# A change to a kernel

A Trainium2 kernel in Tile. Each change is traced through the code before it is run; then its result is given, and at the end why.

## The inputs

From the reference program:

~~~python
D_MODEL = 1024
BATCH = 1
SEQ = 256
DEPTH = 2
GRID_W = 64
CTX_LEN = 256
HEAD_DIM = 128
N_HEADS = D_MODEL // HEAD_DIM
N_KV_HEADS = N_HEADS // 4
Q_GROUP = N_HEADS // N_KV_HEADS
Q_BLOCK = 128
ATTN_SCALE = HEAD_DIM ** -0.5
ROPE_THETA = 10000.0
ROPE_PAIRS = HEAD_DIM // 4
CONV_WIDTH = 31
CONV_CH = D_MODEL
POOL_WINDOWS = (2, 4, 8, 16)
POOL_GROUPS = len(POOL_WINDOWS)
POOL_CH = D_MODEL
POOL_GROUP_CH = POOL_CH // POOL_GROUPS
N_BRANCH = 3
D_FF = 2816
FFN_CONV_WIDTH = 3
N_MOD = 6
ATTN_W = N_HEADS * HEAD_DIM
KV_W = N_KV_HEADS * HEAD_DIM
Q_END = ATTN_W
K_END = Q_END + KV_W
V_END = K_END + KV_W
CONV_END = V_END + 2 * CONV_CH
POOL_END = CONV_END + POOL_CH
D_IN = POOL_END + N_BRANCH * D_MODEL
DEEPNORM_ALPHA = (2 * DEPTH) ** 0.25
DEEPNORM_BETA = (8 * DEPTH) ** -0.25
LN_EPS = 1e-5
RMS_EPS = 1e-6
kernel_name = "hybrid_gated_parallel_diffusion_trunk"
_drawn_inputs = setup_inputs
def setup_inputs(seed: int = 0) -> dict:
    key = jax.random.key(seed)
    ks = iter(jax.random.split(key, 32))
    def nrm(shape, scale):
        return jax.random.normal(next(ks), shape, jnp.float32) * scale
    L = DEPTH
    D = D_MODEL
    return {
        'x': nrm((BATCH, SEQ, D), 1.0),
        'c': nrm((BATCH, D), 1.0),
        'ctx': nrm((BATCH, CTX_LEN, D), 1.0),
        'c_ctx': nrm((D,), 1.0),
        'w_ada': nrm((L, D, N_MOD * D), 0.5 * D ** -0.5),
        'b_ada': nrm((L, N_MOD * D), 0.02),
        'w_in': nrm((L, D, D_IN), D ** -0.5),
        'b_in': nrm((L, D_IN), 0.02),
        'q_gain': 1.0 + nrm((L, HEAD_DIM), 0.02),
        'k_gain': 1.0 + nrm((L, HEAD_DIM), 0.02),
        'conv_dw_w': nrm((L, CONV_WIDTH, CONV_CH), CONV_WIDTH ** -0.5),
        'conv_dw_b': nrm((L, CONV_CH), 0.02),
        'conv_ln_g': 1.0 + nrm((L, CONV_CH), 0.02),
        'conv_ln_b': nrm((L, CONV_CH), 0.02),
        'conv_pw_w': nrm((L, CONV_CH, D), CONV_CH ** -0.5),
        'conv_pw_b': nrm((L, D), 0.02),
        'pool_w': nrm((L, POOL_GROUPS, POOL_GROUP_CH, POOL_GROUP_CH), POOL_GROUP_CH ** -0.5),
        'pool_scale': 1.0 + nrm((L, POOL_CH), 0.1),
        'w_out': nrm((L, D, D), DEEPNORM_BETA * D ** -0.5),
        'b_out': nrm((L, D), 0.02),
        'ln1_g': 1.0 + nrm((L, D), 0.02),
        'ln1_b': nrm((L, D), 0.02),
        'ln2_g': 1.0 + nrm((L, D), 0.02),
        'ln2_b': nrm((L, D), 0.02),
        'w_up': nrm((L, D, 2 * D_FF), D ** -0.5),
        'ffn_dw_w': nrm((L, FFN_CONV_WIDTH, D_FF), FFN_CONV_WIDTH ** -0.5),
        'ffn_dw_b': nrm((L, D_FF), 0.02),
        'w_down': nrm((L, D_FF, D), DEEPNORM_BETA * D_FF ** -0.5),
    }
def setup_inputs(seed=0):
    import zlib
    import numpy as np
    out = dict(_drawn_inputs(seed))
    spreads = {}
    factors = {'ctx': 8.0,
     'c_ctx': 4.779,
     'b_ada': 5.272,
     'b_in': 8.0,
     'q_gain': 8.0,
     'k_gain': 8.0,
     'conv_dw_b': 8.0,
     'conv_ln_g': 53.038,
     'conv_ln_b': 49.801,
     'conv_pw_b': 37.945,
     'pool_scale': 7.399,
     'b_out': 22.359,
     'ffn_dw_b': 22.582}
    for name, (base, spread) in spreads.items():
        noise = np.random.default_rng([zlib.crc32(name.encode()), seed]).standard_normal(out[name].shape)
        drawn = base * np.exp(spread * noise) if base else spread * noise
        out[name] = jnp.asarray(drawn.astype(out[name].dtype))
    for name, factor in factors.items():
        out[name] = (out[name] * factor).astype(out[name].dtype)
    return out
~~~

## The kernel

This version passes the check below.

~~~python
from contextlib import ExitStack
import concourse.bass as bass
import concourse.tile as tile
from concourse import mybir
from concourse._compat import with_exitstack
F32 = mybir.dt.float32
F32R = mybir.dt.float32r
AF = mybir.ActivationFunctionType
ALU = mybir.AluOpType
AX = mybir.AxisListType
P = 128
DEPTH = 2
D = 1024
KT = 8
SEQ = 256
NTOK = 512
NH = 8
HD = 128
DFF = 2816
FT = 22
KTAPS = 31
Q_END, K_END, V_END = 1024, 1280, 1536
CONV_END, POOL_END = 3584, 4608
ALPHA = float((2 * DEPTH) ** 0.25)
LN_EPS = 1e-5
RMS_EPS = 1e-6
WINDOWS = (2, 4, 8, 16)
CH = 1024
NW = 4
NRAW = 4
LA = 4
LS = 2
NSLOT = 62
NFF = 4
TAPS_LATER = 60
NTAPS = ((12, 6, 12, 1000), (10, 6, 10, 1000))
_VEC = [
    ("b_in", 60), ("b_ada", 48), ("dw_b", 8), ("cln_g", 8), ("cln_b", 8), ("pw_b", 8),
    ("pscale", 8), ("b_out", 8), ("ln1_g", 8), ("ln1_b", 8), ("ln2_g", 8), ("ln2_b", 8),
    ("fdw_b", 22), ("fdw_w", 66), ("dw_w", 248),
]
VOFF = {}
_o = 0
for _n, _w in _VEC:
    VOFF[_n] = _o
    _o += _w
NV = _o
_ADA = {
    (0, "mix"): ((0, 2), (0, 4), (0, 3)), (0, "ln1"): ((0, 5),), (0, "up"): ((1, 1), (1, 0)),
    (1, "ln0"): ((1, 2),), (1, "mix"): ((1, 4), (1, 3)), (1, "ln1"): ((1, 5),),
}
def _spread(main, extra):
    res, n = [], 0
    for i, x in enumerate(main):
        res.append(x)
        while n < len(extra) and n * len(main) < (i + 1) * len(extra):
            res.append(extra[n])
            n += 1
    return res
def weight_order(l):
    o = [("conv", l, j, h) for j in range(8) for h in range(2)]
    o += [("k", l, 0), ("k", l, 1), ("v", l, 0), ("v", l, 1)]
    o += [("q", l, i, h) for i in range(4) for h in range(2)]
    for i in range(4):
        o += [(n, l, 2 * i + c) for n in ("g0", "g2", "pool") for c in range(2)]
        if i:
            o += [("plw", l, i - 1)]
    o += [("g1", l, 0), ("g1", l, 1), ("plw", l, 3)]
    o += [("g1", l, c) for c in range(2, 8)]
    o += [("pw", l, c) for c in range(8)]
    ada = {ph: [("ada", a, m, k) for a, m in _ADA.get((l, ph), ()) for k in range(KT)] for ph in ("ln0", "mix", "ln1", "up")}
    conv, o = o[:4], o[4:]
    o = conv + ada["ln0"] + _spread(o, ada["mix"])
    o += [("wout", l, c) for c in range(8)]
    up = [("up", l, j, h) for j in range(FT) for h in range(2)]
    o += up[:4] + ada["ln1"] + _spread(up[4:], ada["up"])
    o += [("down", l, c, p) for c in range(8) for p in range(3)]
    return o
def full_order():
    first = [[("ad0", 0, hf, m, k) for m in (1, 0) for k in range(4)] for hf in range(2)]
    o = weight_order(0)
    conv = o[:4]
    mixed = sum(([conv[i]] + first[1][2 * i:2 * i + 2] for i in range(4)), [])
    return first[0] + mixed + [x for x in o if x not in conv] + weight_order(1)
ORDER = full_order()
def width(it):
    if it[0] == "plw":
        return 512
    if it[0] == "down":
        return (1024, 1024, 768)[it[3]]
    return 1024
OFFSET, _o = {}, 0
for _it in ORDER:
    OFFSET[_it] = _o
    _o += P * width(_it)
NWST = _o
@with_exitstack
def trunk(ctx: ExitStack, tc: tile.TileContext, xT, cT, wst, vec, brow, grow, rope, icnt, ident, out):
    nc = tc.nc
    V, A, G, PE, SP = nc.vector, nc.scalar, nc.gpsimd, nc.tensor, nc.sync
    const = ctx.enter_context(tc.tile_pool(name="const", bufs=1))
    wp = ctx.enter_context(tc.tile_pool(name="wp", bufs=NW))
    sp = ctx.enter_context(tc.tile_pool(name="sp", bufs=1))
    st = ctx.enter_context(tc.tile_pool(name="st", bufs=4))
    pmm = ctx.enter_context(tc.tile_pool(name="pmm", bufs=4, space=bass.MemoryType.PSUM))
    pax = ctx.enter_context(tc.tile_pool(name="pax", bufs=3, space=bass.MemoryType.PSUM))
    pad = ctx.enter_context(tc.tile_pool(name="pad", bufs=1, space=bass.MemoryType.PSUM))
    cnt = [0]
    def uid(name):
        cnt[0] += 1
        return f"{name}{cnt[0]}"
    def S(dt=F32, name="s"):
        return sp.tile([P, 512], dt, tag="s", name=uid(name), bufs=NSLOT)
    def mmb():
        return pmm.tile([P, 512], F32, tag="mm", name=uid("mm"))
    def aux():
        return pax.tile([P, 512], F32, tag="ax", name=uid("ax"))
    def sm(w, name, bufs=None):
        return st.tile([P, w], F32, tag=f"sm_{name}", name=uid(name), bufs=bufs)
    ID = const.tile([P, P], F32, name="ID")
    ct = const.tile([P, KT, 2], F32, name="ct")
    A.dma_start(ct, cT.rearrange("p (k s) -> p k s", s=2))
    A.dma_start(ID, ident)
    vt = [const.tile([P, NV], F32, name=f"vt{l}") for l in range(DEPTH)]
    A.dma_start(vt[0], vec[0])
    mhalf = const.tile([P, 4], F32, name="mhalf")
    V.memset(mhalf, -0.5)
    def col(l, name, j, n=1):
        o = VOFF[name] + j
        return vt[l][:, o:o + n]
    raw, split = {}, {}
    nxt = {"load": 0, "split": 0, "use": 0}
    others = [i for i, it in enumerate(ORDER) if it[0] not in ("ada", "ad0")]
    ahead = [([j for j in others if j > i] + [len(ORDER) - 1] * LS)[LS - 1] for i in range(len(ORDER))]
    def load_to(i):
        while nxt["load"] <= min(i, len(ORDER) - 1):
            it = ORDER[nxt["load"]]
            w, o = width(it), OFFSET[it]
            t = wp.tile([P, CH], F32, tag="raw", name=f"raw{nxt['load']}", bufs=NRAW)
            SP.dma_start(t[:, :w], wst[o:o + P * w].rearrange("(p c) -> p c", p=P))
            raw[it] = t
            nxt["load"] += 1
    def split_to(i):
        while nxt["split"] <= min(i, len(ORDER) - 1):
            n = nxt["split"]
            it = ORDER[n]
            nxt["split"] += 1
            load_to(n)
            if it[0] in ("ada", "ad0"):
                continue
            w = width(it)
            hi = wp.tile([P, CH], F32R, tag="hi", name=f"hi{n}")
            lo = wp.tile([P, CH], F32R, tag="lo", name=f"lo{n}")
            r = raw.pop(it)
            A.activation(hi[:, :w], r[:, :w], AF.Copy)
            V.tensor_tensor(lo[:, :w], r[:, :w], hi[:, :w].bitcast(F32), op=ALU.subtract)
            split[it] = (hi, lo)
    def take(it):
        while True:
            i = nxt["use"]
            nxt["use"] += 1
            load_to(i + LA)
            split_to(ahead[i])
            if ORDER[i] == it:
                return raw.pop(it) if it[0] == "ad0" else split.pop(it)
            ada(*ORDER[i][1:])
    def take_ada():
        while ORDER[nxt["use"]][0] == "ada":
            i = nxt["use"]
            nxt["use"] += 1
            load_to(i + LA)
            split_to(ahead[i])
            ada(*ORDER[i][1:])
    sc = const.tile([P, KT, 32], F32, name="sc")
    V.memset(sc, 0.0)
    A.activation(sc[:, :, 0:2], ct, AF.Silu)
    mods = {}
    ada_ps = {}
    def ada(l, m, k):
        w = raw.pop(("ada", l, m, k))
        if k == 0:
            ada_ps[l, m] = pad.tile([P, 256], F32, tag="ad", name=uid("ad"))
        ps = ada_ps[l, m]
        for j in range(4):
            PE.matmul(
                ps[32 * j:32 * j + 32, :], sc[:, k, :], w[:, j * 256:(j + 1) * 256], start=(k == 0), stop=(k == KT - 1),
            )
        if k == KT - 1:
            del ada_ps[l, m]
            row = sm(256, "adarow", bufs=1)
            V.tensor_copy(row, ps)
            pt = aux()
            for b in range(2):
                PE.transpose(pt[:, b * P:(b + 1) * P], row[:, b * P:(b + 1) * P], ID)
            mt = const.tile([P, KT, 2], F32, name=f"mod{l}_{m}")
            V.tensor_tensor(
                mt.rearrange("p (j b) s -> p b j s", b=2),
                pt[:, :256].rearrange("p (b j x) -> p b j x", b=2, j=4)[:, :, :, 0:2],
                col(l, "b_ada", m * 8, 8).rearrange("p (j b) -> p b j", b=2).unsqueeze(3).to_broadcast([P, 2, 4, 2]),
                op=ALU.add,
            )
            mods[l, m] = mt
    def bc2(c):
        return c.unsqueeze(2).to_broadcast([P, KT, 2])
    def mm3(ps, pairs, first=True, last=True):
        n = len(pairs)
        for i, ((lh, ll), (rh, rl)) in enumerate(pairs):
            PE.matmul(ps, lh, rh, start=(first and i == 0), stop=False)
            PE.matmul(ps, lh, rl, start=False, stop=False)
            PE.matmul(ps, ll, rh, start=False, stop=(last and i == n - 1))
    def part(hl, a, b):
        return hl[0][:, a:b], hl[1][:, a:b]
    def lo_of(src, hi, T):
        lo = S(F32R, name="lo")
        V.tensor_tensor(lo[:, :T], src[:, :T], hi[:, :T].bitcast(F32), op=ALU.subtract)
        return lo
    def hilo(src, T):
        hi = S(F32R, name="hi")
        A.activation(hi[:, :T], src[:, :T], AF.Copy)
        return hi, lo_of(src, hi, T)
    def v3(t, ns):
        return t[:, :ns * SEQ].rearrange("p (s t) -> p s t", s=ns)
    def half(s):
        return slice(s * SEQ, (s + 1) * SEQ)
    def mmB(w, src, T, ps=None, s=None):
        ps = mmb() if ps is None else ps
        a, b = (0, T) if s is None else (s * SEQ, (s + 1) * SEQ)
        mm3(ps[:, a:b], [(part(w, k * P, (k + 1) * P), part(src[k], a, b)) for k in range(len(src))])
        return ps
    class Norm:
        def __init__(self):
            self.nat, self.stats = {}, {}
        def feed(self, i, s, pair):
            a = aux()
            for tt in range(2):
                for c2 in range(2):
                    o = s * SEQ + tt * P
                    PE.transpose(a[:, tt * 256 + c2 * P:tt * 256 + (c2 + 1) * P], pair[c2][:, o:o + P], ID)
            n = S(name="nat")
            A.activation(n, a, AF.Copy)
            self.nat[i, s] = n
            for tt in range(2):
                if (s, tt) not in self.stats:
                    self.stats[s, tt] = st.tile([P, 4, 6], F32, tag="bst", name=uid("bst"), bufs=5)
                V.bn_stats(self.stats[s, tt][:, i, :], a[:, tt * 256:(tt + 1) * 256])
        def norm(self, s):
            mv = sm(4, "mv")
            for tt in range(2):
                V.bn_aggr(mv[:, 2 * tt:2 * tt + 2], self.stats[s, tt].rearrange("p a b -> p (a b)"))
            ve, rs = sm(2, "ve"), sm(2, "lrs")
            V.tensor_scalar(ve, mv.rearrange("p (t x) -> p t x", x=2)[:, :, 1], LN_EPS, None, op0=ALU.add)
            G.tensor_tensor(rs, ve, mhalf[:, :2], op=ALU.pow)
            nm = sm(2, "nm")
            V.scalar_tensor_tensor(
                nm, mv.rearrange("p (t x) -> p t x", x=2)[:, :, 0], -1.0, rs, op0=ALU.mult, op1=ALU.mult,
            )
            for i in range(4):
                n = self.nat[i, s]
                for tt in range(2):
                    if i % 2:
                        A.activation(
                            n[:, half(tt)], n[:, half(tt)], AF.Identity, scale=rs[:, tt:tt + 1], bias=nm[:, tt:tt + 1],
                        )
                    else:
                        V.tensor_scalar(
                            n[:, half(tt)], n[:, half(tt)], mv[:, 2 * tt:2 * tt + 1], rs[:, tt:tt + 1],
                            op0=ALU.subtract, op1=ALU.mult,
                        )
        def back(self, i, s):
            a = aux()
            for c2 in range(2):
                for tt in range(2):
                    o = tt * 256 + c2 * P
                    PE.transpose(a[:, c2 * 256 + tt * P:c2 * 256 + (tt + 1) * P], self.nat[i, s][:, o:o + P], ID)
            return a
    class Residual:
        def __init__(self, gmod, xres, ns):
            self.ln, self.gmod, self.xres, self.ns, self.sT = Norm(), gmod, xres, ns, {}
        def feed(self, c, ps, s):
            if c not in self.sT:
                self.sT[c] = S(name="sT")
            V.scalar_tensor_tensor(
                self.sT[c][:, half(s)], ps[:, half(s)], self.gmod[:, c, s:s + 1], self.xres[c][:, half(s)],
                op0=ALU.mult, op1=ALU.add,
            )
            if c % 2:
                self.ln.feed(c // 2, s, (self.sT[c - 1], self.sT[c]))
        def norm(self, s):
            self.ln.norm(s)
        def modulated(self, s, sA, sB, ag, ab, hs, xs, keep=True):
            for i in range(4):
                a = self.ln.back(i, s)
                for c2 in range(2):
                    c = 2 * i + c2
                    if c not in hs:
                        hs[c] = S(F32R, name="hh"), S(F32R, name="hl")
                    hh, hl = hs[c]
                    src = a[:, half(c2)]
                    A.activation(hh[:, half(s)], src, AF.Identity, scale=sA[:, c, s:s + 1], bias=sB[:, c, s:s + 1])
                    t = S(name="h32")
                    V.tensor_scalar(
                        t[:, :SEQ], src, sA[:, c, s:s + 1], sB[:, c, s:s + 1], op0=ALU.mult, op1=ALU.add,
                    )
                    V.tensor_tensor(hl[:, half(s)], t[:, :SEQ], hh[:, half(s)].bitcast(F32), op=ALU.subtract)
                    if keep:
                        if c not in xs:
                            xs[c] = S(name="xr")
                        A.activation(xs[c][:, half(s)], src, AF.Identity, scale=ag[:, c:c + 1], bias=ab[:, c:c + 1])
    def affine(l, name, shift, scale, tag):
        sA = const.tile([P, KT, 2], F32, name=f"sA{tag}")
        sB = const.tile([P, KT, 2], F32, name=f"sB{tag}")
        V.tensor_scalar(sA, scale, 1.0, None, op0=ALU.add)
        V.tensor_tensor(sB, sA, bc2(col(l, name + "_b", 0, 8)), op=ALU.mult)
        V.tensor_tensor(sB, sB, shift, op=ALU.add)
        V.tensor_tensor(sA, sA, bc2(col(l, name + "_g", 0, 8)), op=ALU.mult)
        ag = const.tile([P, KT], F32, name=f"ag{tag}")
        ab = const.tile([P, KT], F32, name=f"ab{tag}")
        V.tensor_scalar(ag, col(l, name + "_g", 0, 8), ALPHA, None, op0=ALU.mult)
        V.tensor_scalar(ab, col(l, name + "_b", 0, 8), ALPHA, None, op0=ALU.mult)
        return sA, sB, ag, ab
    xr = [S(name="x") for k in range(KT)]
    for k in range(4):
        A.dma_start(xr[k], xT[k])
    for m in range(2):
        mods[0, m] = const.tile([P, KT, 2], F32, name=f"mod0_{m}")
    one_p = const.tile([P, KT, 2], F32, name="one_p")
    hT = []
    convpre = {}
    def ad0(ps, hf, m, kk):
        w = take(("ad0", 0, hf, m, kk))
        for k2 in range(2):
            for j in range(4):
                o = k2 * 512 + j * P
                PE.matmul(
                    ps[32 * j:32 * j + 32, m * P:(m + 1) * P], sc[:, 2 * kk + k2, :], w[:, o:o + P],
                    start=(kk + k2 == 0), stop=(kk + k2 == 4),
                )
    def ad0_end(ps, hf):
        row = sm(256, "adarow", bufs=1)
        V.tensor_copy(row, ps)
        pt = aux()
        hk = slice(4 * hf, 4 * hf + 4)
        for m in (1, 0):
            PE.transpose(pt[:, m * P:(m + 1) * P], row[:, m * P:(m + 1) * P], ID)
        for m in (1, 0):
            V.tensor_tensor(
                mods[0, m][:, hk, :], pt[:, m * P:(m + 1) * P].rearrange("p (j x) -> p j x", j=4)[:, :, 0:2],
                col(0, "b_ada", m * 8 + 4 * hf, 4).unsqueeze(2).to_broadcast([P, 4, 2]), op=ALU.add,
            )
        V.tensor_scalar(one_p[:, hk, :], mods[0, 1][:, hk, :], 1.0, None, op0=ALU.add)
        for k in range(4 * hf, 4 * hf + 4):
            hi, h32 = S(F32R, name="hi"), S(name="h32")
            for s in range(2):
                sh, sl = mods[0, 0][:, k, s:s + 1], one_p[:, k, s:s + 1]
                A.activation(hi[:, half(s)], xr[k][:, half(s)], AF.Identity, scale=sl, bias=sh)
                V.tensor_scalar(h32[:, half(s)], xr[k][:, half(s)], sl, sh, op0=ALU.mult, op1=ALU.add)
            hT.append((hi, lo_of(h32, hi, NTOK)))
    def conv_half(w, ps, hf):
        mm3(
            ps, [(part(w, k * P, (k + 1) * P), part(hT[k], 0, NTOK)) for k in range(4 * hf, 4 * hf + 4)],
            first=(hf == 0), last=(hf == 1),
        )
    halves = [(m, kk) for m in (1, 0) for kk in range(4)]
    ps = pad.tile([P, 256], F32, tag="ad", name=uid("ad"))
    for m, kk in halves:
        ad0(ps, 0, m, kk)
    ad0_end(ps, 0)
    for k in range(4, 8):
        A.dma_start(xr[k], xT[k])
    A.dma_start(vt[1], vec[1])
    ps = pad.tile([P, 256], F32, tag="ad", name=uid("ad"))
    for i in range(4):
        it = ("conv", 0, i // 2, i % 2)
        convpre[it] = take(it), mmb()
        conv_half(*convpre[it], 0)
        for m, kk in halves[2 * i:2 * i + 2]:
            ad0(ps, 1, m, kk)
    ad0_end(ps, 1)
    for w, b in convpre.values():
        conv_half(w, b, 1)
    xres = None
    later = []
    for l in range(DEPTH):
        last = l == DEPTH - 1
        ns = 1 if last else 2
        T = ns * SEQ
        nt = T // P
        mixctx = ExitStack()
        mp = mixctx.enter_context(tc.tile_pool(name=f"mix{l}", bufs=1))
        gr = mp.tile([P, 4, P], F32, name="gr")
        A.dma_start(gr, grow[l:l + 1, :].to_broadcast([P, 512]).rearrange("p (a d) -> p a d", a=4))
        rt = mp.tile([P, 2, 2, P], F32, name="rt")
        A.dma_start(rt, rope.rearrange("p (a t d) -> p a t d", a=2, t=2))
        gc = mp.tile([P, 2, 2, 2, P], F32, name="gc")
        for a in range(2):
            for b in range(2):
                G.tensor_tensor(
                    gc[:, a, b], rt[:, b], gr[:, 2 * a + b:2 * a + b + 1, :].to_broadcast([P, 2, P]), op=ALU.mult,
                )
        bg = []
        def run_bg(phase):
            with tc.high_priority(offset=-TAPS_LATER):
                for _ in range(min(NTAPS[l][phase], len(bg))):
                    bg.pop(0)()
        gl, H = {}, {}
        cln = Norm()
        def taps(j):
            def first():
                H[j] = S(name="H")
                V.tensor_scalar(
                    H[j][:, :T], gl[j][:, :T], col(l, "dw_w", 15 * 8 + j), col(l, "dw_b", j), op0=ALU.mult, op1=ALU.add,
                )
            def tap(k):
                d = k - 15
                a, b = max(0, -d), min(SEQ, SEQ - d)
                h, g = v3(H[j], ns), v3(gl[j], ns)
                V.scalar_tensor_tensor(
                    h[:, :, a:b], g[:, :, a + d:b + d], col(l, "dw_w", k * 8 + j), h[:, :, a:b], op0=ALU.mult, op1=ALU.add,
                )
            fs = [first]
            for k in range(KTAPS):
                if k != 15:
                    fs.append(lambda k=k: tap(k))
            return fs
        def cfeed(j):
            for s in range(ns):
                cln.feed(j // 2, s, (H[j - 1], H[j]))
        for j in range(8):
            pa, pg = (
                convpre[it][1] if l == 0 and j < 2 else mmB(convpre.get(it) or take(it), hT, T) for it in (("conv", l, j, 0), ("conv", l, j, 1))
            )
            sg = S(name="sg")
            A.activation(sg[:, :T], pg[:, :T], AF.Sigmoid, bias=col(l, "b_in", 12 + 8 + j))
            gl[j] = S(name="gl")
            V.scalar_tensor_tensor(
                gl[j][:, :T], pa[:, :T], col(l, "b_in", 12 + j), sg[:, :T], op0=ALU.add, op1=ALU.mult,
            )
            if j % 2:
                for f0, f1 in zip(taps(j - 1), taps(j)):
                    bg += [f0, f1]
                bg.append(lambda j=j: cfeed(j))
            run_bg(0)
            if j == 1:
                while later:
                    later.pop(0)()
        def natural(its, boff, nts):
            bq = mp.tile([P, 256], F32, tag="bq", name=uid("bq"), bufs=2)
            A.dma_start(bq, brow[l:l + 1, boff:boff + 256].to_broadcast([P, 256]))
            ws = [take(it) for it in its]
            res = []
            for tp in range(nts // 2):
                ps = mmb()
                for tt in range(2):
                    t0 = (2 * tp + tt) * P
                    mm3(
                        ps[:, tt * 256:(tt + 1) * 256],
                        [(part(hT[k], t0, t0 + P), part(ws[k // 4], (k % 4) * 256, (k % 4 + 1) * 256)) for k in range(KT)],
                    )
                sb = S(name="nat")
                V.tensor_tensor(
                    sb.rearrange("p (t n) -> p t n", t=2), ps.rearrange("p (t n) -> p t n", t=2),
                    bq.unsqueeze(1).to_broadcast([P, 2, 256]), op=ALU.add,
                )
                res.append(sb)
            return res
        def sumsq(sb):
            sq = S(name="sq")
            ss = sm(4, "ss")
            for i in range(4):
                A.activation(sq[:, i * HD:(i + 1) * HD], sb[:, i * HD:(i + 1) * HD], AF.Square, accum_out=ss[:, i:i + 1])
            return ss
        def rotate(sb, tp, which):
            x4 = sb.rearrange("p (t h d) -> p t h d", t=2, h=2)
            o = S(name="rot")
            o4 = o.rearrange("p (t h d) -> p t h d", t=2, h=2)
            if tp == 0:
                cg = gc[:, which, 0].unsqueeze(2).to_broadcast([P, 2, 2, P])
                sgn = gc[:, which, 1].unsqueeze(2).to_broadcast([P, 2, 2, P])
                b = S(name="rotb")
                b4 = b.rearrange("p (t h d) -> p t h d", t=2, h=2)
                G.tensor_tensor(b4[:, :, :, 0:64], x4[:, :, :, 64:128], sgn[:, :, :, 0:64], op=ALU.mult)
                G.tensor_tensor(b4[:, :, :, 64:128], x4[:, :, :, 0:64], sgn[:, :, :, 64:128], op=ALU.mult)
                V.tensor_tensor(o4, x4, cg, op=ALU.mult)
                V.tensor_tensor(o, o, b, op=ALU.add)
            else:
                g = gr[:, 2 * which:2 * which + 1, :].to_broadcast([P, 4, P])
                V.tensor_tensor(
                    o.rearrange("p (a d) -> p a d", a=4), sb.rearrange("p (a d) -> p a d", a=4), g, op=ALU.mult,
                )
            return o
        kT = []
        knat = natural([("k", l, 0), ("k", l, 1)], 1024, 4)
        krot = []
        for tp in range(2):
            ss = sumsq(knat[tp])
            rs = sm(4, "krs")
            V.tensor_scalar(ss, ss, 1.0 / HD, RMS_EPS, op0=ALU.mult, op1=ALU.add)
            G.tensor_tensor(rs, ss, mhalf, op=ALU.pow)
            kn = S(name="kn")
            for i in range(4):
                A.activation(kn[:, i * HD:(i + 1) * HD], knat[tp][:, i * HD:(i + 1) * HD], AF.Copy, scale=rs[:, i:i + 1])
            krot.append(rotate(kn, tp, 1))
        run_bg(1)
        vnat = natural([("v", l, 0), ("v", l, 1)], 1280, 4)
        for h in range(2):
            pt = aux()
            for t in range(4):
                PE.transpose(
                    pt[:, t * P:(t + 1) * P], krot[t // 2][:, (t % 2) * 256 + h * P:(t % 2) * 256 + (h + 1) * P], ID,
                )
            kt = S(name="kT")
            A.activation(kt, pt, AF.Copy)
            kT.append(kt)
        run_bg(1)
        qT, rq = {}, {}
        def q_transpose(i, qrot):
            for h2 in range(2):
                pt = aux()
                for t in range(nt):
                    PE.transpose(
                        pt[:, t * P:(t + 1) * P], qrot[t // 2][:, (t % 2) * 256 + h2 * P:(t % 2) * 256 + (h2 + 1) * P], ID,
                    )
                qt = S(name="qT")
                A.activation(qt[:, :T], pt[:, :T], AF.Copy)
                qT[2 * i + h2] = qt
        pend = None
        for i in range(4):
            qn = natural([("q", l, i, 0), ("q", l, i, 1)], 256 * i, nt)
            qrot = []
            for tp in range(nt // 2):
                ss = sumsq(qn[tp])
                r = sm(4, "rq", bufs=9)
                V.tensor_scalar(ss, ss, HD * RMS_EPS, None, op0=ALU.add)
                G.tensor_tensor(r, ss, mhalf, op=ALU.pow)
                rq[i, tp] = r
                qrot.append(rotate(qn[tp], tp, 0))
            if pend:
                q_transpose(*pend)
            pend = (i, qrot)
            run_bg(1)
        def softmax(p, ps_s, r):
            mx, nb, rs, ri = sm(1, "mx"), sm(1, "nb"), sm(1, "rs"), sm(1, "ri")
            V.tensor_reduce(mx, ps_s, axis=AX.X, op=ALU.max, negate=True)
            V.tensor_tensor(nb, mx, r, op=ALU.mult)
            A.activation(p, ps_s, AF.Exp, scale=r, bias=nb, accum_out=rs)
            V.reciprocal(ri, rs)
            A.activation(p, p, AF.Copy, scale=ri)
        def attn_probs(h):
            kv = h // 4
            hh = h % 2
            res = {}
            for qt in range(2):
                r = rq[h // 2, 0][:, qt * 2 + hh:qt * 2 + hh + 1]
                s_ps = aux()
                PE.matmul(s_ps, qT[h][:, qt * P:(qt + 1) * P], kT[kv], start=True, stop=True)
                p = S(name="p")
                softmax(p, s_ps, r)
                res[qt] = (p, 0, (0, 1, 2, 3))
            if not last:
                s_ps = aux()
                p = S(name="p")
                for q2 in range(2):
                    PE.matmul(
                        s_ps[:, half(q2)], qT[h][:, (2 + q2) * P:(3 + q2) * P], kT[kv][:, 256:512], start=True, stop=True,
                    )
                for q2 in range(2):
                    softmax(p[:, half(q2)], s_ps[:, half(q2)], rq[h // 2, 1][:, q2 * 2 + hh:q2 * 2 + hh + 1])
                    res[2 + q2] = (p, q2 * 256, (2, 3))
            return res
        def attn_out(h, ps_):
            kv = h // 4
            pts = {}
            for qt, (p, c0, kts) in ps_.items():
                if c0 == 0:
                    t_ps = aux()
                    for kt in range(4):
                        PE.transpose(t_ps[:, kt * P:(kt + 1) * P], p[:, kt * P:(kt + 1) * P], ID)
                    pt = S(name="pT")
                    A.activation(pt, t_ps, AF.Copy)
                pts[qt] = pt
            o = aux()
            for qt, (p, c0, kts) in ps_.items():
                for n, kt in enumerate(kts):
                    PE.matmul(
                        o[:, qt * P:(qt + 1) * P],
                        vnat[kt // 2][:, (kt % 2) * 256 + kv * P:(kt % 2) * 256 + (kv + 1) * P],
                        pts[qt][:, c0 + n * P:c0 + (n + 1) * P],
                        start=(n == 0), stop=(n == len(kts) - 1),
                    )
            m = S(name="m")
            V.tensor_tensor(m[:, :T], o[:, :T], gate.pop((0, h))[:, :T], op=ALU.mult)
            mt[h] = m
        mt = {}
        gate = {}
        def gates(b, c):
            ps = mmB(take((f"g{b}", l, c)), hT, T)
            g = S(name="g")
            A.activation(g[:, :T], ps[:, :T], AF.Sigmoid, bias=col(l, "b_in", 36 + 8 * b + c))
            gate[b, c] = g
        def madd(c, src):
            V.tensor_tensor(mt[c][:, :T], mt[c][:, :T], src[:, :T], op=ALU.add)
        def pooled(g):
            w = 2 << g
            res = []
            ic = mp.tile([P, SEQ], F32, tag="ic", name=uid("ic"), bufs=2)
            A.dma_start(ic, icnt[g:g + 1, :].to_broadcast([P, SEQ]))
            for c2 in range(2):
                ps = mmB(take(("pool", l, 2 * g + c2)), hT, T)
                u = mp.tile([P, 2, 272], F32, tag="pu", name=uid("pu"), bufs=2)
                V.memset(u[:, :ns, 0:8], 0.0)
                V.memset(u[:, :ns, 264:272], 0.0)
                A.activation(u[:, :ns, 8:264], v3(ps, ns), AF.Identity, bias=col(l, "b_in", 28 + 2 * g + c2))
                cur = u
                for lev in range(g + 1):
                    a = 1 << lev
                    nx = mp.tile([P, 2, 272], F32, tag="pl", name=uid("pl"), bufs=3)
                    lo, hi = a, 272 - (a if lev else 0)
                    sh0, sh1 = (-1, 0) if lev == 0 else (-a // 2, a // 2)
                    V.tensor_tensor(
                        nx[:, :ns, lo:hi], cur[:, :ns, lo + sh0:hi + sh0], cur[:, :ns, lo + sh1:hi + sh1], op=ALU.add,
                    )
                    cur = nx
                o = S(name="pooled")
                V.scalar_tensor_tensor(
                    v3(o, ns), cur[:, :ns, 8:264], 1.0 / w, u[:, :ns, 8:264], op0=ALU.mult, op1=ALU.subtract,
                )
                for s in range(ns):
                    oe = o[:, half(s)].rearrange("p (e t) -> p e t", t=8)[:, ::31, :]
                    ce, ue = (x[:, s, 8:264].rearrange("p (e t) -> p e t", t=8)[:, ::31, :] for x in (cur, u))
                    V.tensor_tensor(oe, ce, ic.rearrange("p (e t) -> p e t", t=8)[:, ::31, :], op=ALU.mult)
                    V.tensor_tensor(oe, oe, ue, op=ALU.subtract)
                res.append(hilo(o, T))
            return res
        def mixed(g, pl):
            w = take(("plw", l, g))
            for c2 in range(2):
                c = 2 * g + c2
                ps = mmb()
                mm3(
                    ps[:, :T],
                    [(part(w, k * 256 + c2 * P, k * 256 + c2 * P + P), part(pl[k], 0, T)) for k in range(2)],
                )
                t = S(name="mx")
                V.scalar_tensor_tensor(
                    t[:, :T], ps[:, :T], col(l, "pscale", c), gate.pop((2, c))[:, :T], op0=ALU.mult, op1=ALU.mult,
                )
                madd(c, t)
        pendm = None
        probs = None
        for i in range(4):
            gates(0, 2 * i)
            gates(0, 2 * i + 1)
            if i == 0:
                q_transpose(*pend)
            else:
                attn_out(2 * i - 1, probs)
            probs = attn_probs(2 * i)
            run_bg(2)
            gates(2, 2 * i)
            gates(2, 2 * i + 1)
            attn_out(2 * i, probs)
            probs = attn_probs(2 * i + 1)
            run_bg(2)
            pl = pooled(i)
            if pendm is not None:
                mixed(*pendm)
            pendm = (i, pl)
            run_bg(2)
        gates(1, 0)
        gates(1, 1)
        attn_out(7, probs)
        mixed(*pendm)
        run_bg(3)
        for c in range(2, 8):
            gates(1, c)
        for s in range(ns):
            cln.norm(s)
        cT_ = []
        for i in range(4):
            a = [cln.back(i, s) for s in range(ns)]
            for c2 in range(2):
                c = 2 * i + c2
                hi, sf = S(F32R, name="ch"), S(name="cs")
                for t in (hi, sf):
                    for s in range(ns):
                        A.activation(
                            t[:, half(s)], a[s][:, half(c2)], AF.Silu, scale=col(l, "cln_g", c), bias=col(l, "cln_b", c),
                        )
                cT_.append((hi, lo_of(sf, hi, T)))
        mT = []
        if l == 0:
            xres = []
        for c in range(8):
            ps = mmB(take(("pw", l, c)), cT_, T)
            if l == 0:
                xres.append(S(name="x"))
                A.dma_start(xres[c], xT[c])
            t = S(name="pwo")
            V.scalar_tensor_tensor(
                t[:, :T], ps[:, :T], col(l, "pw_b", c), gate.pop((1, c))[:, :T], op0=ALU.add, op1=ALU.mult,
            )
            madd(c, t)
            mT.append(hilo(mt[c], T))
        mixctx.close()
        for k in range(KT):
            for s in range(ns):
                gb = sm(1, "gb")
                V.tensor_tensor(gb, mods[l, 2][:, k, s:s + 1], col(l, "b_out", k), op=ALU.mult)
                A.activation(
                    xres[k][:, half(s)], xres[k][:, half(s)], AF.Identity, bias=gb, scale=ALPHA if l == 0 else 1.0,
                )
        aff = affine(l, "ln1", mods[l, 3], mods[l, 4], f"m{l}")
        r = Residual(mods[l, 2], xres, ns)
        hs, xs = {}, {}
        for c in range(4 if ns == 2 else 8):
            ps = mmB(take(("wout", l, c)), mT, T)
            for s in range(ns):
                r.feed(c, ps, s)
        up = [(j, h) for j in range(2) for h in range(2)]
        if ns == 2:
            ws = [take(("wout", l, c)) for c in range(4, 8)]
            pss = [mmb() for _ in ws]
            for c in range(4):
                mmB(ws[c], mT, T, pss[c], 0)
                r.feed(4 + c, pss[c], 0)
            r.norm(0)
            for c in range(4):
                mmB(ws[c], mT, T, pss[c], 1)
                r.feed(4 + c, pss[c], 1)
            r.modulated(0, *aff, hs, xs)
            ws = [take(("up", l, j, h)) for j, h in up]
            take_ada()
            pss = [mmb() for _ in ws]
            hT2 = [hs[k] for k in range(KT)]
            for w, ps in zip(ws, pss):
                mmB(w, hT2, T, ps, 0)
            r.norm(1)
            r.modulated(1, *aff, hs, xs)
            for w, ps in zip(ws, pss):
                mmB(w, hT2, T, ps, 1)
            upps = dict(zip(up, pss))
        else:
            ws = [take(("up", l, j, h)) for j, h in up]
            take_ada()
            r.norm(0)
            r.modulated(0, *aff, hs, xs)
            hT2 = [hs[k] for k in range(KT)]
            upps = {x: mmB(w, hT2, T) for x, w in zip(up, ws)}
        xres = [xs[k] for k in range(KT)]
        ffctx = ExitStack()
        fp = ffctx.enter_context(tc.tile_pool(name=f"ff{l}", bufs=1))
        act = {}
        for j in range(FT):
            pa = upps.get((j, 0)) or mmB(take(("up", l, j, 0)), hT2, T)
            pu = upps.get((j, 1)) or mmB(take(("up", l, j, 1)), hT2, T)
            acc = fp.tile([P, 512], F32, tag="acc", name=uid("acc"), bufs=3)
            A.activation(
                acc[:, :T], pa[:, :T], AF.Identity, scale=col(l, "fdw_w", FT + j), bias=col(l, "fdw_b", j),
            )
            a3, p3 = v3(acc, ns), v3(pa, ns)
            V.scalar_tensor_tensor(
                a3[:, :, 1:], p3[:, :, :-1], col(l, "fdw_w", j), a3[:, :, 1:], op0=ALU.mult, op1=ALU.add,
            )
            V.scalar_tensor_tensor(
                a3[:, :, :-1], p3[:, :, 1:], col(l, "fdw_w", 2 * FT + j), a3[:, :, :-1], op0=ALU.mult, op1=ALU.add,
            )
            A.activation(acc[:, :T], acc[:, :T], AF.Silu)
            V.tensor_tensor(acc[:, :T], acc[:, :T], pu[:, :T], op=ALU.mult)
            if j < NFF:
                hi = fp.tile([P, 512], F32R, tag="ah", name=uid("ah"), bufs=NFF)
                lo = fp.tile([P, 512], F32R, tag="al", name=uid("al"), bufs=NFF)
            else:
                hi, lo = S(F32R, name="ah"), S(F32R, name="al")
            A.activation(hi[:, :T], acc[:, :T], AF.Copy)
            V.tensor_tensor(lo[:, :T], acc[:, :T], hi[:, :T].bitcast(F32), op=ALU.subtract)
            act[j] = (hi, lo)
        def down(c, ps, ws, s=None):
            a, b = (0, T) if s is None else (s * SEQ, (s + 1) * SEQ)
            mm3(ps[:, a:b], [(part(ws[j // 8], j % 8 * P, (j % 8 + 1) * P), part(act[j], a, b)) for j in range(FT)])
        r = Residual(mods[l, 5], xres, ns)
        for c in range(KT - (ns == 2)):
            ps = mmb()
            down(c, ps, [take(("down", l, c, p)) for p in range(3)])
            for s in range(ns):
                r.feed(c, ps, s)
        if not last:
            aff = affine(l, "ln2", mods[1, 0], mods[1, 1], "n")
            ws = [take(("down", l, 7, p)) for p in range(3)]
            ps = mmb()
            hs, xs = {}, {}
            down(7, ps, ws, 0)
            r.feed(7, ps, 0)
            r.norm(0)
            down(7, ps, ws, 1)
            for j in range(4):
                it = ("conv", 1, j // 2, j % 2)
                convpre[it] = take(it)
            take_ada()
            r.feed(7, ps, 1)
            r.modulated(0, *aff, hs, xs)
            hT = [hs[k] for k in range(KT)]
            xres = [xs[k] for k in range(KT)]
            later.append(lambda r=r: r.norm(1))
            later.append(lambda r=r, aff=aff, hs=hs: r.modulated(1, *aff, hs, {}, keep=False))
        else:
            r.norm(0)
            for i in range(4):
                a = r.ln.back(i, 0)
                for c2 in range(2):
                    c = 2 * i + c2
                    o = S(name="o")
                    A.activation(
                        o[:, :T], a[:, half(c2)], AF.Identity, scale=col(l, "ln2_g", c), bias=col(l, "ln2_b", c),
                    )
                    SP.dma_start(out[c * P:(c + 1) * P, :], o[:, :T])
        ffctx.close()
def _tiles(w):
    import numpy as np
    k, n = w.shape
    return np.ascontiguousarray(w.reshape(k // P, P, n).transpose(1, 0, 2)).reshape(P, -1)
def _lay_out(inp):
    import numpy as np
    a = {k: np.asarray(v) for k, v in inp.items()}
    perm = np.arange(HD).reshape(2, 2, 32).transpose(1, 0, 2).reshape(-1)
    swap = np.concatenate([perm[64:], perm[:64]])
    hperm = np.concatenate([h * HD + perm for h in range(10)])
    x = np.concatenate([a["x"][0], a["ctx"][0]], axis=0)
    xT = np.ascontiguousarray(x.T.reshape(KT, P, NTOK))
    c2 = np.stack([a["c"][0], a["c_ctx"]], axis=1)
    cT = np.ascontiguousarray(c2.reshape(KT, P, 2).transpose(1, 0, 2)).reshape(P, 2 * KT)
    wst = []
    for it in ORDER:
        kind, l = it[:2]
        if kind == "ad0":
            c = D * it[3] + 512 * it[2]
            w = a["w_ada"][l][256 * it[4]:256 * (it[4] + 1), c:c + 512]
        elif kind == "ada":
            w = a["w_ada"][l][P * it[3]:P * (it[3] + 1), D * it[2]:D * (it[2] + 1)]
        elif kind == "plw":
            w = a["pool_w"][l, it[2]]
        elif kind in ("pw", "wout"):
            w = a["conv_pw_w" if kind == "pw" else "w_out"][l][:, P * it[2]:P * (it[2] + 1)]
        elif kind == "up":
            o = it[3] * DFF + it[2] * P
            w = a["w_up"][l][:, o:o + P]
        elif kind == "down":
            w = a["w_down"][l][D * it[3]:D * (it[3] + 1), it[2] * P:(it[2] + 1) * P]
        else:
            win = a["w_in"][l]
            if kind in ("q", "k", "v"):
                h = it[-1]
                c = {"q": hperm[256 * it[2]:256 * (it[2] + 1)], "k": hperm[Q_END:K_END], "v": np.arange(K_END, V_END)}[kind]
                w = win[512 * h:512 * (h + 1), c]
            else:
                o = {"conv": V_END, "pool": CONV_END, "g0": POOL_END, "g1": POOL_END + D, "g2": POOL_END + 2 * D}[kind]
                o += it[2] * P + (it[3] * D if kind == "conv" else 0)
                w = win[:, o:o + P]
        wst.append(_tiles(w).reshape(-1))
    def cols(v):
        return np.ascontiguousarray(v.reshape(-1, P).T)
    names = {
        "b_ada": "b_ada", "dw_b": "conv_dw_b", "cln_g": "conv_ln_g", "cln_b": "conv_ln_b", "pw_b": "conv_pw_b",
        "pscale": "pool_scale", "b_out": "b_out", "ln1_g": "ln1_g", "ln1_b": "ln1_b", "ln2_g": "ln2_g",
        "ln2_b": "ln2_b", "fdw_b": "ffn_dw_b", "fdw_w": "ffn_dw_w", "dw_w": "conv_dw_w", "b_in": "b_in",
    }
    vec = np.stack([
        np.concatenate([cols(a[names[n]][l].reshape(-1)) for n, _ in _VEC], axis=1) for l in range(DEPTH)
    ])
    brow = np.stack([np.concatenate([a["b_in"][l][hperm], a["b_in"][l][K_END:V_END]]) for l in range(DEPTH)])
    grow = np.stack([
        np.concatenate([a["q_gain"][l][perm], a["q_gain"][l][swap], a["k_gain"][l][perm], a["k_gain"][l][swap]])
        for l in range(DEPTH)
    ])
    f = np.float32
    n = np.arange(SEQ)
    inv = f(10000.0) ** (-np.arange(32, dtype=f) / f(32))
    ang = np.stack([(n // 64).astype(f), (n % 64).astype(f)], axis=1)[:, :, None] * inv
    co, si = np.cos(ang).reshape(SEQ, 64), np.sin(ang).reshape(SEQ, 64)
    C = np.concatenate([co, co], axis=1)
    Sn = np.concatenate([-si, si], axis=1)
    rope = np.stack([C, Sn]).astype(f).reshape(2, 2, P, HD).transpose(2, 0, 1, 3)
    icnt = np.stack([
        1.0 / (np.clip(n - w // 2 + w, 0, SEQ) - np.clip(n - w // 2, 0, SEQ)) for w in WINDOWS
    ]).astype(f)
    return {
        "xT": xT, "cT": cT, "wst": np.concatenate(wst), "vec": vec, "brow": brow, "grow": grow,
        "rope": np.ascontiguousarray(rope).reshape(P, -1), "icnt": icnt, "ident": np.eye(P, dtype=f),
    }
def kernel(**inputs):
    import numpy as np
    import concourse.bacc as bacc
    from concourse.bass_utils import run_bass_kernel_spmd
    nc = bacc.Bacc("TRN2", target_bir_lowering=False, num_devices=1)
    arrays, args = {}, []
    for name, arr in _lay_out(inputs).items():
        arr = np.ascontiguousarray(arr)
        arrays[f"in_{name}"] = arr
        args.append(nc.dram_tensor(f"in_{name}", arr.shape, mybir.dt.from_np(arr.dtype), kind="ExternalInput").ap())
    args.append(nc.dram_tensor("out_x", (D, SEQ), F32, kind="ExternalOutput").ap())
    with tile.TileContext(nc) as tc:
        trunk(tc, *args)
    r = run_bass_kernel_spmd(nc, [arrays], core_ids=[0])
    return np.ascontiguousarray(r.results[0]["out_x"].T)[None]
~~~

## The check

Each version is built for the chip and then run in the instruction-level simulator with its race detector on. The run must end, and the outputs must be finite and agree with the reference within bounds. A version can fail by a data race, a semaphore race, a deadlock, NaN or inf, wrong values, a read of memory that it has not written, or a refusal by the build. The simulator fills memory that was never written with NaN and refuses most reads of bytes that still belong to an earlier tile. Tile gives a tile its slot at its first write; tiles of one tag take their slots in the order in which the code first writes them, while other ready work may be reordered; a deadlock over slots is found when the kernel is built.

## Change 1, to the kernel above

~~~diff
--- before.py
+++ after.py
@@ -227,6 +227,11 @@
         a, b = (0, T) if s is None else (s * SEQ, (s + 1) * SEQ)
         mm3(ps[:, a:b], [(part(w, k * P, (k + 1) * P), part(src[k], a, b)) for k in range(len(src))])
         return ps
+    def mm_by_k(its, src, ks, T, s=None):
+        a, b = (0, T) if s is None else (s * SEQ, (s + 1) * SEQ)
+        for k in ks:
+            for w, ps in its:
+                mm3(ps[:, a:b], [(part(w, k * P, (k + 1) * P), part(src[k], a, b))], first=(k == 0), last=(k == KT - 1))
     class Norm:
         def __init__(self):
             self.nat, self.stats = {}, {}
@@ -355,11 +360,6 @@
                 A.activation(hi[:, half(s)], xr[k][:, half(s)], AF.Identity, scale=sl, bias=sh)
                 V.tensor_scalar(h32[:, half(s)], xr[k][:, half(s)], sl, sh, op0=ALU.mult, op1=ALU.add)
             hT.append((hi, lo_of(h32, hi, NTOK)))
-    def conv_half(w, ps, hf):
-        mm3(
-            ps, [(part(w, k * P, (k + 1) * P), part(hT[k], 0, NTOK)) for k in range(4 * hf, 4 * hf + 4)],
-            first=(hf == 0), last=(hf == 1),
-        )
     halves = [(m, kk) for m in (1, 0) for kk in range(4)]
     ps = pad.tile([P, 256], F32, tag="ad", name=uid("ad"))
     for m, kk in halves:
@@ -372,12 +372,11 @@
     for i in range(4):
         it = ("conv", 0, i // 2, i % 2)
         convpre[it] = take(it), mmb()
-        conv_half(*convpre[it], 0)
+        mm_by_k([convpre[it]], hT, range(4), NTOK)
         for m, kk in halves[2 * i:2 * i + 2]:
             ad0(ps, 1, m, kk)
     ad0_end(ps, 1)
-    for w, b in convpre.values():
-        conv_half(w, b, 1)
+    mm_by_k(convpre.values(), hT, range(4, 8), NTOK)
     xres = None
     later = []
     for l in range(DEPTH):
@@ -425,9 +424,12 @@
         def cfeed(j):
             for s in range(ns):
                 cln.feed(j // 2, s, (H[j - 1], H[j]))
+        if l == 1:
+            convpre = {it: (w, mmb()) for it, (w, _) in convpre.items()}
+            mm_by_k(convpre.values(), hT, range(KT), T)
         for j in range(8):
             pa, pg = (
-                convpre[it][1] if l == 0 and j < 2 else mmB(convpre.get(it) or take(it), hT, T) for it in (("conv", l, j, 0), ("conv", l, j, 1))
+                convpre[it][1] if j < 2 else mmB(take(it), hT, T) for it in (("conv", l, j, 0), ("conv", l, j, 1))
             )
             sg = S(name="sg")
             A.activation(sg[:, :T], pg[:, :T], AF.Sigmoid, bias=col(l, "b_in", 12 + 8 + j))
@@ -690,8 +692,10 @@
         mT = []
         if l == 0:
             xres = []
+        its = [(take(("pw", l, c)), mmb()) for c in range(4)]
+        mm_by_k(its, cT_, range(KT), T)
         for c in range(8):
-            ps = mmB(take(("pw", l, c)), cT_, T)
+            ps = its[c][1] if c < 4 else mmB(take(("pw", l, c)), cT_, T)
             if l == 0:
                 xres.append(S(name="x"))
                 A.dma_start(xres[c], xT[c])
@@ -730,22 +734,21 @@
             r.modulated(0, *aff, hs, xs)
             ws = [take(("up", l, j, h)) for j, h in up]
             take_ada()
-            pss = [mmb() for _ in ws]
+            its = [(w, mmb()) for w in ws]
             hT2 = [hs[k] for k in range(KT)]
-            for w, ps in zip(ws, pss):
-                mmB(w, hT2, T, ps, 0)
+            mm_by_k(its, hT2, range(KT), T, 0)
             r.norm(1)
             r.modulated(1, *aff, hs, xs)
-            for w, ps in zip(ws, pss):
-                mmB(w, hT2, T, ps, 1)
-            upps = dict(zip(up, pss))
+            mm_by_k(its, hT2, range(KT), T, 1)
         else:
             ws = [take(("up", l, j, h)) for j, h in up]
             take_ada()
             r.norm(0)
             r.modulated(0, *aff, hs, xs)
             hT2 = [hs[k] for k in range(KT)]
-            upps = {x: mmB(w, hT2, T) for x, w in zip(up, ws)}
+            its = [(w, mmb()) for w in ws]
+            mm_by_k(its, hT2, range(KT), T)
+        upps = {x: ps for x, (_, ps) in zip(up, its)}
         xres = [xs[k] for k in range(KT)]
         ffctx = ExitStack()
         fp = ffctx.enter_context(tc.tile_pool(name=f"ff{l}", bufs=1))
@@ -794,7 +797,7 @@
             down(7, ps, ws, 1)
             for j in range(4):
                 it = ("conv", 1, j // 2, j % 2)
-                convpre[it] = take(it)
+                convpre[it] = take(it), None
             take_ada()
             r.feed(7, ps, 1)
             r.modulated(0, *aff, hs, xs)
~~~

### Trace

1. The hunks in order.
   - `mm_by_k(its, src, ks, T, s)` is new: k outer, (weight, bank) pairs inner, `first=(k == 0)`, `last=(k == KT - 1)`. It touches `mm` banks, `hi`/`lo` weights and source tiles.
   - `conv_half` is removed.
   - The prologue calls `mm_by_k([convpre[it]], hT, range(4), NTOK)`, and later `mm_by_k(convpre.values(), hT, range(4, 8), NTOK)`.
   - At `l == 1` a new block rebuilds `convpre` with a fresh `mmb()` per entry and runs all eight k. The `pa, pg` line now reads `convpre[it][1]` for `j < 2` in both layers.
   - `pw`: four weights and four banks are taken up front; c = 4..7 stay as before.
   - `up`: both branches use `mm_by_k`, and `upps` is built after them.
   - End of layer 0: `convpre[it] = take(it), None`.

2. Helper semantics. Do groups open at once clear each other's bits? Each `mmb()` is `[P, 512]` F32, 2048 bytes, one full bank, so the interleaved groups lie in different banks. The Trainium skill's PSUM page states that a `first_mm` matmul clears only the bank and quadrants it writes. With k = 0, `first=True` gives `start=True` to one matmul per bank; k = 1..6 give neither flag; k = 7 gives `stop`. That equals `mm3` over eight pairs. Closed for banks used whole.

3. Halves in `up`, ns = 2. Pass s = 0 writes columns 0:256 of four banks through k = 7. Pass s = 1 then starts each bank with `start=True` on columns 256:512. Bits of the bank are cleared, but the data of 0:256 stays and nothing adds to it again. Matmuls complete in program order on TensorE, and both halves are accesses to the same tile. Closed.

4. Prologue. For i = 0, `[convpre[it]]` is `[((hi, lo), ps)]`, and k = 0..3 uses `hT[0..3]`, filled by `ad0_end(ps, 0)`. For k = 4..7 the order is k-outer over four banks, after `ad0_end(ps, 1)` appended `hT[4..7]`. The dict view can be iterated once per k. At this point the dict has four entries. `stop` falls at k = 7 for each. Closed.

5. `pw`. Four takes precede any matmul. `take` of pw c splits two non-ada items further, so pw 0..3 fill four `hi` slots and the splits of pw 4 and pw 5 wait for pw 0 and pw 1 to be released. Their matmuls need only splits of pw 0..3 and `cT_`, all written earlier, so they proceed and release the slots. Four `mm` banks are filled; c = 0 reads its bank, and c = 4 takes it after that read. The existing `wout` lines also hold four taken weights in this shape. Closed by the order of the dependences.

6. `up`. `its` holds four banks allotted at their first write, k = 0. `upps` keys (0,0), (0,1), (1,0), (1,1) match the order of `up`. In the last layer `hT2` is set before use. Closed.

7. The `l == 1` block. Which entries does `convpre` hold there? It starts as `convpre = {}`. The prologue adds `("conv", 0, 0, 0)`, `("conv", 0, 0, 1)`, `("conv", 0, 1, 0)`, `("conv", 0, 1, 1)`. The layer loop only indexes it: `convpre[it][1] if j < 2`; there is no `pop`, no `del` and no rebinding in layer 0. At the end of layer 0, `convpre[it] = take(it), None` adds four keys with layer 1. So `convpre.items()` yields eight entries, the layer-0 ones first.

8. What does the comprehension do with eight? `{it: (w, mmb()) for it, (w, _) in convpre.items()}` makes eight `mm` tiles. `mm_by_k(convpre.values(), hT, range(KT), T)` then issues, for k = 0, 3 matmuls on each of the four layer-0 weights and 3 on each of the four layer-1 weights; so too for a middle trip k = 4 and for k = 7. The layer-0 results are read by nobody, since the loop for l = 1 looks up only keys with 1. Wrong values therefore do not come from those banks. In the earlier code, stale layer-0 entries were harmless because only `convpre.get(it)` with l = 1 keys touched them.

9. Does the extra read of the layer-0 weights matter for slots? `hi` and `lo` are `wp` tiles with `bufs=NW`, 4 slots each. `split_to` skips `ad0` and `ada`, so the first four `hi` tiles in ORDER are exactly the four conv items of layer 0 (`conv = o[:4]`, mixed in behind the first `ad0` run). The fifth is `("conv", 0, 2, 0)`: `weight_order(0)` lists j outer and h inner, and it follows the first four. A tile's release depends on all its accessors. Before the change, the last accessor of `hi` for `("conv", 0, 0, 0)` was its k = 7 group in the prologue. Now it is the k = 7 matmul in the `l == 1` block.

10. Follow the fifth tile. `A.activation(hi[:, :w], r[:, :w], AF.Copy)` for `("conv", 0, 2, 0)` is its first write and needs a free `hi` slot. All four are held by the layer-0 conv weights until the matmuls at `l == 1`. Those matmuls read `hT`, rebound at the end of layer 0 to `hs`, produced by `r.modulated(0, ...)` after layer 0's `down`. That depends on layer 0's attention, pooling, conv and FFN, all of which use weights split after the fifth. For example, layer 0's j = 2 conv group reads this fifth tile. So fifth `hi` write → release → layer-1 matmul → layer-0 outputs → fifth `hi` write: a cycle.

11. Could reordering break it? Tiles of one tag are first written in code order, so no later `hi` can go first; and the needed matmul reads data that does not exist until the cycle is passed. No schedule avoids it. `lo` holds the same cycle.

12. The `mm` side, for completeness. Eight tiles over four slots at k = 0: the fifth's first write waits for the first's k = 7 matmul, which follows it in the code but is independent of it, so reordering could free it. This is never reached, because step 10 stops far earlier.

13. Weighing. Step 10 is certain on every schedule and is met at the second trip of layer 0's weight stream, before any value can be judged. A read of another tile's bytes is the alternative shape, but the slots are held until all accessors are done, so the waiting comes first. The forecast is a deadlock over the `hi`/`lo` slots, found when the kernel is built, caused by the stale layer-0 keys in `convpre`.

Verdict before the run: it deadlocks (chance of passing: 3 in 100).

### Result

The version deadlocked.

~~~text
DeadlockException: Deadlock detected!
Tile pu333_2802 (needed by I-2803, InstMemset from kernel.py::612) is waiting for a slot of tag 'pu' of pool 'mix0' (bufs=2); all of that tag's slots are held by pu252_2362, pu258_2415.
Tile bq109_1346 (needed by I-1347, InstDMACopy from kernel.py::450) is waiting for a slot of tag 'bq' of pool 'mix0' (bufs=2); all of that tag's slots are held by bq100_1204, bq84_1040.
Tile ic424_3264 (needed by I-3265, InstDMACopy from kernel.py::608) is waiting for a slot of tag 'ic' of pool 'mix0' (bufs=2); all of that tag's slots are held by ic250_2329, ic331_2769.
Tile hi20_330 (needed by I-332, InstActivation from kernel.py::155) is waiting for a slot of tag 'hi' of pool 'wp' (bufs=4); all of that tag's slots are held by hi11_132, hi14_252, hi17_291, hi8_122.
Tile raw26_562 (needed by I-563, InstDMACopy from kernel.py::140) is waiting for a slot of tag 'raw' of pool 'wp' (bufs=4); all of that tag's slots are held by raw20_328, raw22_365, raw23_392, raw25_555.
If the tiles on a line above must be live at the same time, raise bufs= for their tag or give some of them another tag.
  line 903, in kernel: with tile.TileContext(nc) as tc:
~~~

## Trying a fix

Steps 7 to 10 found it: `hi20_330` waits because `hi8_122`, `hi11_132`, `hi14_252` and `hi17_291`, the four layer-0 conv weights, await the layer-1 matmuls. A repair must keep layer-0 entries out of the rebuilt `convpre`; filtering there changes neither loop order nor lookups.

~~~diff
--- before.py
+++ after.py
@@ -426,5 +426,5 @@
                 cln.feed(j // 2, s, (H[j - 1], H[j]))
         if l == 1:
-            convpre = {it: (w, mmb()) for it, (w, _) in convpre.items()}
+            convpre = {it: (w, mmb()) for it, (w, _) in convpre.items() if it[1] == l}
             mm_by_k(convpre.values(), hT, range(KT), T)
         for j in range(8):
~~~

Only four layer-1 keys remain, so the layer-0 `hi` and `lo` tiles are released after the prologue, and four `mm` tiles fit four banks. The `pw` block holds four weights while two later splits wait, but its matmuls do not need those splits. At layer 1 only columns 0:256 of `hT` are read, already written by `r.modulated(0, ...)`. A slot cycle among `raw` tiles and interleaved `ada` items in `pw` is the remaining risk, and looks small. Chance of passing: 90 in 100.

The patched version passed the check.

The passing run confirms that limiting the rebuilt `convpre` to layer-1 keys is enough, and that the `pw` risk named in the forecast did not materialise; it was not run on a chip. The forecast's sentence on the columns of `hT` holds for the new block, not for all of layer 1: `natural` is called with `nts` = 4 for k and v there and reads columns 256:512 too, which the `later` calls write. The patch cures the fault and adds no order. It gives up neither an overlap nor a part of the change: layer 1 still runs its four conv items k-outer. The other hunks passed only together, and no run tested one alone.

## Why change 1 failed

A tile's slot is released only after all its accessors, a Tile rule. A cycle closes when all slots of a tag are held by tiles that each have an accessor depending on a later tile of that tag, which can get its slot only when one of them is released. First writes within a tag keep code order, so no order of the other work gets around it.

Before the change, `convpre` held the same stale keys, but layer 1 looked it up by layer-1 key only. The weights in the old entries therefore had no reader after the prologue, and their slots came free.

On a chip. The build stops while the instructions are being ordered, so no program exists and nothing reaches a chip.

The trace in hindsight. Steps 7 to 10 decided it: eight keys, then the late reader, then the four `hi` slots.

One false phrase, in step 8: "only `convpre.get(it)` with l = 1 keys touched them". Those keys return the layer-1 entries; nothing in layer 1 touched the stale ones, so the harmlessness it claims stands.

Step 11's `lo` claim agrees with the code, but the message prints no `lo` line. Step 12's doubt about eight `mm` tiles on four slots is not settled by the runs; the patched version makes only four there.

To carry over. When a change turns keyed lookups of a long-lived dict into a loop over all its entries, list the entries held at that point: a stale one gives an old tile a late reader, and its slot stays held until then.
